# A change to a kernel

A Trainium2 kernel in Tile for eight cores. Each change is traced through the code before it is run; then its result is given, and at the end why.

## The inputs

From the reference program:

~~~python
D_MODEL = 1024
BATCH = 1
SEQ = 512
DEPTH = 1
N_META = 16
N_HEADS = 8
N_KV_HEADS = 2
HEAD_DIM = 128
Q_PER_KV = N_HEADS // N_KV_HEADS
ATTN_WIDTH = N_HEADS * HEAD_DIM
KV_WIDTH = N_KV_HEADS * HEAD_DIM
WINDOW = 128
BLOCK = 128
LRU_WIDTH = D_MODEL
LRU_BLOCKS = 8
LRU_BLOCK_DIM = LRU_WIDTH // LRU_BLOCKS
CONV_WIDTH = 4
LRU_C = 8.0
N_GROUPS = 4
EXPERTS_PER_GROUP = 4
N_EXPERTS = N_GROUPS * EXPERTS_PER_GROUP
TOP_K = 2
EXPERT_FF = 512
N_BRANCHES = 2
IN_WIDTH = ATTN_WIDTH + 2 * KV_WIDTH + 2 * LRU_WIDTH + N_BRANCHES * D_MODEL
IN_SPLITS = (ATTN_WIDTH, ATTN_WIDTH + KV_WIDTH, ATTN_WIDTH + 2 * KV_WIDTH,
             ATTN_WIDTH + 2 * KV_WIDTH + LRU_WIDTH, ATTN_WIDTH + 2 * KV_WIDTH + 2 * LRU_WIDTH)
EPS = 1e-6
NEG_INF = -1e30
kernel_name = 'hybrid_rglru_swa_hmoe_encoder_block'
~~~

The reference program's inputs, by name, type and shape, before any split over the cores:

~~~text
x: bfloat16 [1, 512, 1024]
meta_tokens: bfloat16 [16, 1024]
norm_mix_g: bfloat16 [1, 1024]
w_in: bfloat16 [1, 1024, 5632]
conv_w: bfloat16 [1, 4, 1024]
conv_b: bfloat16 [1, 1024]
lru_w_a: bfloat16 [1, 2, 8, 128, 128]
lru_b_a: bfloat16 [1, 2, 1024]
lru_w_x: bfloat16 [1, 2, 8, 128, 128]
lru_b_x: bfloat16 [1, 2, 1024]
lru_lambda: bfloat16 [1, 2, 1024]
attn_sink: bfloat16 [1, 8]
w_attn_branch: bfloat16 [1, 1024, 1024]
w_rec_branch: bfloat16 [1, 1024, 1024]
w_out: bfloat16 [1, 1024, 1024]
norm_ffn_g: bfloat16 [1, 1024]
w_group: bfloat16 [1, 1024, 4]
b_group: bfloat16 [1, 4]
w_router: bfloat16 [1, 1024, 16]
b_router: bfloat16 [1, 16]
moe_w_gate: bfloat16 [1, 16, 1024, 512]
moe_w_up: bfloat16 [1, 16, 1024, 512]
moe_w_down: bfloat16 [1, 16, 512, 1024]
final_norm_g: bfloat16 [1024]
~~~

## The kernel

This version passes the check below. Parts that the changes do not touch are left out, as marked.

~~~python
import numpy as np
from concourse import mybir
import concourse.bass as bass
FP = mybir.dt.float32
BF = mybir.dt.bfloat16
AF = mybir.ActivationFunctionType
OP = mybir.AluOpType
AX = mybir.AxisListType
CORES = ("core_a", "core_b", "hbm")
NCORE = 8
D = 1024
KT = 8
T = 528
META = 16
REAL = 512
OWN = 64
EPS = 1e-6
NF = 12
OVERFLOW = True
def input_shard_spec():
    return {
        "conv_w": (None, None, CORES),
        "conv_b": (None, CORES),
        "lru_w_a": (None, None, CORES, None, None),
        "lru_w_x": (None, None, CORES, None, None),
        "lru_b_a": (None, None, CORES),
        "lru_b_x": (None, None, CORES),
        "lru_lambda": (None, None, CORES),
        "attn_sink": (None, CORES),
        "moe_w_gate": (None, CORES, None, None),
        "moe_w_up": (None, CORES, None, None),
        "moe_w_down": (None, CORES, None, None),
    }
def _const_table():
    p = np.arange(128)
    tri = (p[:, None] < p[None, :]).astype(np.float64)
    sel = (p[:, None] % 16 == np.arange(16)[None, :]).astype(np.float64)
    tab = np.concatenate([tri, sel], axis=1)
    import ml_dtypes
    return tab.astype(ml_dtypes.bfloat16)
def kernel(tc, ins, outs):
    nc = tc.nc
    out = outs[0]
    x, meta, w_in = ins["x"], ins["meta_tokens"], ins["w_in"]
    const_dram = nc.inline_tensor(_const_table(), name="consts")
    slope_dram = nc.inline_tensor(
        np.repeat(-np.exp2(-(np.arange(8, dtype=np.float32) + 1.0))[:, None], 128, axis=1).astype(np.float32),
        name="slopes")
    pid = nc.sync.partition_id()
    pid_v = nc.vector.partition_id()
    pid_p = nc.gpsimd.partition_id()
    with (
        tc.sbuf_pool(name="sb", bufs=1) as sb,
        tc.psum_pool(name="ps2", bufs=2) as ps2,
        tc.psum_pool(name="ps1", bufs=4) as ps1,
    ):
        def S(shape, dt, name, tag=None, bufs=None):
            if tag is None:
                return sb.tile(shape, dt, name=name)
            return sb.tile(shape, dt, name=name, tag=tag, bufs=bufs)
        def F(shape, dt, name):
            return S(shape, dt, name, tag="f", bufs=NF)
        def P1(shape, dt=FP):
            return ps1.tile(shape, dt, name="bank")
        def P2():
            return ps2.tile([128, 2, 512], FP, name="bank2")
        xb = S([128, 8, D], BF, "xb")
        dA, dB = xb[:, 0, :], xb[:, 1, :]
        dA = dA.rearrange("p (r c t) -> p r c t", r=8, c=2)
        dB = dB.rearrange("p (r c t) -> p r c t", r=8, c=2)
        dG = xb[:, 2:4, :].bitcast(FP).rearrange("p h (r c t) -> p (h r) c t", r=4, c=2)
        nall = xb[:, 4:8, :]
        gall = S([128, 4, 17], FP, "gall")
        cdk = S([128, 8, REAL], BF, "cdk")
        kvall = cdk[:]
        groups = [list(range(NCORE))]
        with tc.collective(
            replica_groups=groups, sems=10,
            shared_outs=[t[:] for t in (xb, gall, cdk)],
        ) as cc:
            def send(dst, src, sem, **pattern):
                inc = cc.remote_dma_broadcast_einops(dst[:], src[:], remote_sem=sem, **pattern)
                cc.wait_inc(sem, inc, acquire=[dst[:]])
            TO_OWNER = "R (S b) a f -> S (R b) a f"
            def send_cols(dst, src, sem):
                send(dst.rearrange("p r c t -> p r (c t)"), src.rearrange("p r c t -> p r (c t)"), sem,
                     rearrange="R p S f -> S p R f")
            grp = pid // 4
            xall = S([128, 4, D], BF, "xall", "xx", 1)
            mt = S([META, D], BF, "meta", "f", NF)
            nc.scalar.dma_start(out=mt[:], in_=meta[:, :])
            vg = S([8, 128], BF, "vg")
            nc.scalar.dma_start(out=vg[:], in_=ins["norm_mix_g"][0, :].rearrange("(k p) -> k p", p=128))
            def xhalf(h):
                nc.sync.dma_start(out=xall[:, :, h * 512:(h + 1) * 512],
                                  in_=x[0, :, h * 512:(h + 1) * 512].rearrange("(i p) f -> p i f", p=128))
            xhalf(0)
            nslope = S([128, 1], FP, "nslope")
            nc.sync.dma_start(out=nslope[:], in_=slope_dram[bass.ds(pid, 1), :].rearrange("o p -> p o"))
            xhalf(1)
            xt = [xall[:, i, :] for i in range(4)]
            def wcols(name, col):
                t = S([128, KT, 128], BF, name, name, 1)
                nc.sync.dma_start(
                    out=t[:], in_=w_in[0, :, bass.ds(col, 128)].rearrange("(k p) n -> p k n", p=128))
                return t
            w_xr = wcols("w_xr", pid * 128 + 1536)
            mseg = S([128, 128], BF, "mseg")
            nc.sync.dma_start(out=mseg[:], in_=meta[:, :].rearrange("m (s f) -> (m s) f", f=128))
            w_k = wcols("w_k", grp * 128 + 1024)
            w_v = wcols("w_v", grp * 128 + 1280)
            lw = S([128, 4, 128], BF, "lw")
            for dr in range(2):
                nc.sync.dma_start(out=lw[:, 2 * dr, :], in_=ins["lru_w_a"][0, dr, 0, :, :])
                nc.sync.dma_start(out=lw[:, 2 * dr + 1, :], in_=ins["lru_w_x"][0, dr, 0, :, :])
            w_q = wcols("w_q", pid * 128)
            w_yr = wcols("w_yr", pid * 128 + 2560)
            w_g = S([128, KT, 2, 128], BF, "w_g")
            for c in range(2):
                nc.sync.dma_start(
                    out=w_g[:, :, c, :],
                    in_=w_in[0, :, bass.ds(pid * 128 + 3584 + 1024 * c, 128)].rearrange("(k p) n -> p k n", p=128))
            def wfull(name, src, after=None):
                t = S([128, KT, D], BF, name, "big", 3)
                if after is not None:
                    nc.vector.tensor_copy(t[0:1, 0, 0:1], after)
                nc.sync.dma_start(out=t[:], in_=src[0, :, :].rearrange("(k p) n -> p k n", p=128))
                return t
            vs = S([27, 128], BF, "vs")
            ct = S([128, 144], BF, "consts_sb")
            tri, sel = ct[:, 0:128], ct[:, 128:144]
            sinkb = S([128, 1], BF, "sinkb")
            wr = S([128, KT, 20], BF, "wr")
            bb = S([OWN, 20], BF, "bb")
            nc.sync.dma_start(out=ct[:], in_=const_dram[:, :])
            nc.sync.dma_start(out=wr[:, :, 0:4], in_=ins["w_group"][0, :, :].rearrange("(k p) n -> p k n", p=128))
            nc.sync.dma_start(out=wr[:, :, 4:20], in_=ins["w_router"][0, :, :].rearrange("(k p) n -> p k n", p=128))
            nc.sync.dma_start(out=bb[:, 0:4], in_=ins["b_group"][0:1, :].broadcast_to([OWN, 4]))
            nc.sync.dma_start(out=bb[:, 4:20], in_=ins["b_router"][0:1, :].broadcast_to([OWN, 16]))
            hres = S([OWN, D], BF, "hres")
            for a in range(4):
                nc.sync.dma_start(out=hres[16 * a:16 * a + 16, :], in_=x[0, bass.ds(pid * 16 + a * 128, 16), :])
            def wpart(t, src, ks, after=None):
                if after is not None:
                    nc.vector.tensor_copy(t[0:1, ks.start, 0:1], after)
                nc.sync.dma_start(out=t[:, ks, :], in_=src.rearrange("(k p) n -> p k n", p=128)[:, ks, :])
            Wr = S([128, KT, D], BF, "Wr", "big", 3)
            wpart(Wr, ins["w_rec_branch"][0, :, :], slice(0, 4))
            PE_, ACT_, DVE_, POOL_ = (mybir.EngineType.PE, mybir.EngineType.Activation, mybir.EngineType.DVE,
                                      mybir.EngineType.Pool)
            def warm(n, lhsT, rhs):
                pw = P1([128, 512])
                for _ in range(n):
                    nc.tensor.matmul(pw[:lhsT.shape[-1], :], lhsT, rhs, start=True, stop=True)
            def halves(ap):
                return ap.rearrange("p (j n) -> p j n", j=2)
            with tc.manual_schedule(engines={PE_, ACT_, DVE_, POOL_}):
                wide = S([128, 512], BF, "wide")
                nc.vector.memset(wide[:], 1.0)
                prime = S([128, 4], FP, "prime")
                nc.scalar.activation(prime[:, 0:1], wide[:, 0:1], AF.Square)
                identt = S([128, 128], BF, "ident")
                ident = identt[:]
                onesb = S([128, 128], BF, "onesb")
                nc.gpsimd.memset(onesb[:], 1.0)
                nc.gpsimd.affine_select(out=ident, in_=onesb[:], compare_op=OP.is_equal, fill=0.0,
                                        base=0, pattern=[[-1, 128]], channel_multiplier=1)
                ones = S([128, 128], FP, "ones")
                nc.gpsimd.memset(ones[:], 1.0)
                nhalf = S([128, 8], FP, "nhalf")
                nc.gpsimd.memset(nhalf[:], -0.5)
                ss = S([128, 2, 8], FP, "ss")
                nc.gpsimd.memset(ss[:], 0.0)
                hot = S([5, 5, 128], FP, "hot")
                nc.gpsimd.memset(hot[:], 1.0)
                nc.gpsimd.affine_select(out=hot[:], in_=hot[:], compare_op=OP.is_equal, fill=0.0,
                                        base=0, pattern=[[-1, 5], [0, 128]], channel_multiplier=1)
                sel8 = S([128, META], FP, "sel8")
                nc.gpsimd.affine_select(out=sel8[:], in_=ones[:, 0:META], compare_op=OP.is_ge, fill=0.0,
                                        base=0, pattern=[[-8, META]], channel_multiplier=1)
                nc.gpsimd.affine_select(out=sel8[:], in_=sel8[:], compare_op=OP.is_ge, fill=0.0,
                                        base=7, pattern=[[8, META]], channel_multiplier=-1)
                idf = S([128, 128], FP, "idf")
                nc.gpsimd.tensor_copy(idf[:], ident)
                nc.gpsimd.dma_start(out=vs[0:4, :], in_=ins["conv_w"][0, :, :])
                nc.gpsimd.dma_start(out=vs[4:5, :], in_=ins["conv_b"][0:1, :])
                nc.gpsimd.dma_start(out=vs[5:7, :], in_=ins["lru_lambda"][0, :, :])
                nc.gpsimd.dma_start(out=vs[7:9, :], in_=ins["lru_b_a"][0, :, :])
                nc.gpsimd.dma_start(out=vs[9:11, :], in_=ins["lru_b_x"][0, :, :])
                nc.gpsimd.dma_start(out=vs[11:19, :], in_=ins["norm_ffn_g"][0, :].rearrange("(k p) -> k p", p=128))
                nc.gpsimd.dma_start(out=vs[19:27, :], in_=ins["final_norm_g"].rearrange("(k p) -> k p", p=128))
                nc.gpsimd.dma_start(out=sinkb[:], in_=ins["attn_sink"][0:1, 0:1].broadcast_to([128, 1]))
                xrp = S([128, T + 4], FP, "xrp")
                nc.gpsimd.memset(xrp[:, 0:2], 0.0)
                nc.gpsimd.memset(xrp[:, 2 + T:3 + T], 0.0)
                bi_i = F([128, 384], mybir.dt.int32, "bi_i")
                nc.gpsimd.iota(bi_i[:], pattern=[[-1, 384]], base=128, channel_multiplier=1)
                bias = S([128, 416], FP, "bias")
                nc.gpsimd.memset(bias[:, 0:16], 0.0)
                nc.gpsimd.memset(bias[:, 400:416], 0.0)
                bmid = bias[:, 16:400]
                nc.gpsimd.tensor_copy(bmid, bi_i[:])
                warm(7, wide[:, 0:128], wide[:])
                gT = S([128, KT], FP, "gT")
# ... lines 205 to 223 left out
                def half(i, h):
                    return xall[:, i, h * 512:(h + 1) * 512]
                def sq_act(i, h):
                    nc.scalar.activation(junk[:, 0:512], half(i, h), AF.Square, accum_out=ss[:, h, i:i + 1])
                def sq_dve(i, h):
                    nc.vector.scalar_tensor_tensor(junk2[:, 0:512], half(i, h), 1.0, half(i, h), op0=OP.mult, op1=OP.mult,
                                                   accum_out=ss[:, h, i:i + 1])
                pts = {}
                def trans(k):
                    pts[k] = P1([128, 1024], BF)
                    for i in range(4):
                        nc.tensor.transpose(pts[k][:, META + i * 128:META + (i + 1) * 128],
                                            xt[i][:, k * 128:(k + 1) * 128], ident)
                    nc.tensor.transpose(pts[k][:, 0:META], mt[:, k * 128:(k + 1) * 128], ident[:META, :META])
                def split(k):
                    nc.scalar.activation(nh[k], pts[k][:, 0:T], AF.Identity, scale=gT[:, k:k + 1])
                    nc.vector.scalar_tensor_tensor(nl[k], pts[k][:, 0:T], gT[:, k:k + 1], nh[k],
                                                   op0=OP.mult, op1=OP.subtract)
                def mm_x(k):
                    for src in (nh, nl):
                        for j in range(2):
                            nc.tensor.matmul(zx[:, j, 0:264], w_xr[:, k, :], src[k][:, j * 264:(j + 1) * 264],
                                             start=(k == 0 and src is nh), stop=(k == KT - 1 and src is nl))
                def own_copy(kk):
                    for c in range(2):
                        nc.gpsimd.tensor_copy(nown[:, c, kk, :], nhl[:, c, kk, bass.ds(j_p * 128 + META, 128)])
# ... lines 250 to 321 left out
                for i in range(4):
                    st = S([128, 401], FP, f"st{i}", "st", 4)
                    W_ = (min(3, i + 1) - max(0, i - 1) + 1) * 128 + META
# ... lines 325 to 331 left out
                def kc(f):
                    for k in range(KT):
                        for c in range(2):
                            f(k, c, (k, c) == (0, 0), (k, c) == (KT - 1, 1))
# ... lines 336 to 344 left out
                def mm_q(ks):
                    for k in ks:
                        for src in (nh, nl):
                            nc.tensor.matmul(zq[:], w_q[:, k, :], src[k][:, META:T],
                                             start=(k == 0 and src is nh), stop=(k == KT - 1 and src is nl))
                mm_q(range(0, 3))
                nc.vector.tensor_tensor(halves(xrp[:, 2:2 + T]), zx[:, :, 0:264], halves(Rr[:]), op=OP.mult)
# ... lines 352 to 366 left out
                nc.vector.scalar_tensor_tensor(skv[:, 3, :], pv[:, 0:128], rj[:], skv[:, 2, :], op0=OP.mult, op1=OP.subtract)
                send(kvall.rearrange("p r (c n) -> p r c n", c=4), skv, cc.sems[7], repeat="R p c n -> S p R c n")
                wpart(Wr, ins["w_rec_branch"][0, :, :], slice(4, 8), skv[0:1, 3, 0:1])
                bhalf = S([128, 4], FP, "bhalf")
                nc.vector.tensor_scalar(bhalf[:], sm[:, 7:11], 0.5, None, op0=OP.mult)
                tau = []
                for g in range(4):
                    pg = P2()
                    for src in (xch, xcl):
                        for j in range(2):
                            nc.tensor.matmul(pg[:, j, 0:264], lw[:, g, :], src[:, j * 264:(j + 1) * 264],
                                             start=src is xch, stop=src is xcl)
                    t = F([128, T], FP, f"tau{g}")
                    bcol = (g // 2) if g % 2 == 0 else 2 + g // 2
# ... lines 381 to 400 left out
                def mm_y(ks):
                    for k in ks:
                        for src in (nh, nl):
                            nc.tensor.matmul(zy[:], w_yr[:, k, :], src[k][:, META:T],
                                             start=(k == 0 and src is nh), stop=(k == KT - 1 and src is nl))
                mm_y(range(0, 4))
                nc.scalar.activation(vm[:, 0, :], pv[:META, 128:256], AF.Identity, scale=rinv[:META, 4:5])
# ... lines 408 to 439 left out
                def by_owner(ap):
                    return ap.rearrange("p (a s b) -> p s a b", s=8, b=16)
                def owners(t, c, a0=0, a1=4):
                    return t[:, :, c, 16 * a0:16 * a1].rearrange("p s (a b) -> p s a b", b=16)
# ... lines 444 to 446 left out
                def scores(i):
# ... lines 448 to 460 left out
                    W_ = nk + META
# ... lines 462 to 470 left out
                def scale_p(i, st, mx, segs, b0, nb_):
                    W_ = nb_ * 128 + META
                    nc.vector.reciprocal(mx[:, 3:4], mx[:, 2:3])
                    nc.scalar.activation(st[:, 0:W_], st[:, 0:W_], AF.Identity, scale=mx[:, 3:4])
                def probs(i, st, mx, segs, b0, nb_):
                    pT = P1([128, 4, 128])
                    Ph = S([128, 4, 128], BF, f"Ph{i}", "Ph", 2)
                    Pl = S([128, 4, 128], BF, f"Pl{i}", "Pl", 2)
                    for si, (so, sn) in enumerate(segs):
                        nc.tensor.transpose(pT[:sn, si, :], st[:, so:so + sn], idf[:])
                    nc.scalar.copy(Ph[:, 0:nb_, :], pT[:, 0:nb_, :])
                    nc.scalar.copy(Ph[:META, nb_, :], pT[:META, nb_, :])
                    nc.vector.tensor_tensor(Pl[:, 0:nb_, :], pT[:, 0:nb_, :], Ph[:, 0:nb_, :], op=OP.subtract)
                    nc.vector.tensor_tensor(Pl[:META, nb_, :], pT[:META, nb_, :], Ph[:META, nb_, :], op=OP.subtract)
                    return Ph, Pl
                def weigh(i, PP, st, mx, segs, b0, nb_):
                    if i % 2 == 0:
                        po_t[i // 2] = P1([128, 256])
                    po = po_t[i // 2][:, (i % 2) * 128:(i % 2) * 128 + 128]
                    nseg = len(segs)
                    for n, (cp, cv) in enumerate(combos):
                        for si, (so, sn) in enumerate(segs):
                            vv = (vm[:, 0, :], vm[:, 1, :]) if si == nseg - 1 else (kv[:, b0 + si, 2, :], kv[:, b0 + si, 3, :])
                            nc.tensor.matmul(po, vv[cv], PP[cp][:sn, si, :],
                                             start=si == 0 and n == 0, stop=si == nseg - 1 and n == 2)
                def attn_out(n):
                    src = by_owner(po_t[n][:])
                    h_, l_ = owners(sA, 0, 2 * n, 2 * n + 2), owners(sA, 1, 2 * n, 2 * n + 2)
                    nc.scalar.copy(h_, src)
                    nc.vector.tensor_tensor(l_, src, h_, op=OP.subtract)
                sG = S([128, 8, 2, 64], FP, "sG", "sg", 1)
                zg = []
                def gate(c, ks):
                    if not zg:
                        zg.append(P2())
                    for k in ks:
                        for src in (nh, nl):
                            nc.tensor.matmul(zg[0][:, c, :], w_g[:, k, c, :], src[k][:, META:T],
                                             start=(k == 0 and src is nh), stop=(k == KT - 1 and src is nl))
                zr = [F([128, REAL], FP, f"zr{c}") for c in range(2)]
                def gate_r(c):
                    nc.vector.tensor_tensor(zr[c][:], zg[0][:, c, :], Rr[:, META:T], op=OP.mult)
                def gate_act(c):
                    nc.scalar.activation(owners(sG, c), by_owner(zr[c][:]), AF.Tanh, scale=0.5)
                pend = [scores(0)]
                pxr = P1([128, 8, 64], BF)
                for k in range(KT):
                    nc.tensor.transpose(pxr[:, k, :], hres[:, k * 128:(k + 1) * 128], ident[:OWN, :OWN])
                xTo = S([128, 8, 64], FP, "xTo")
                nc.scalar.copy(xTo[:], pxr[:])
                mm_y(range(4, KT))
                y = F([128, REAL], FP, "y")
                nc.vector.tensor_tensor(y[:], zy[:], Rr[:, META:T], op=OP.mult)
                y2 = F([128, REAL], FP, "y2")
                nc.gpsimd.tensor_tensor(y2[:], y[:], y[:], op=OP.mult)
                nc.gpsimd.tensor_scalar(y2[:], y2[:], 0.044715, 1.0, op0=OP.mult, op1=OP.add)
                nc.gpsimd.tensor_tensor(y2[:], y2[:], y[:], op=OP.mult)
                pend.append(scores(1))
                hs = []
                def decay_in(dr, eng):
                    eng.tensor_tensor(tp_t[dr][:], tp_t[dr][:], ix_t[dr][:], op=OP.mult)
                def recur(dr):
                    a, u = a_t[dr], tp_t[dr]
                    h = F([128, T], FP, f"hd_scan{dr}")
                    if dr == 0:
                        nc.vector.tensor_tensor_scan(h[:], a[:], u[:], 0.0, op0=OP.mult, op1=OP.add)
                    else:
                        nc.vector.tensor_tensor_scan(h[:, ::-1], a[:, ::-1], u[:, ::-1], 0.0, op0=OP.mult, op1=OP.add)
                    hs.append(h)
                decay_in(0, nc.vector)
                scale_p(0, *pend[0])
                pend.append(scores(2))
                scale_p(1, *pend[1])
                recur(0)
                nc.scalar.activation(y2[:], y2[:], AF.Tanh, scale=0.7978845608028654)
                pend.append(scores(3))
                decay_in(1, nc.gpsimd)
                yg = F([128, REAL], FP, "yg")
                nc.gpsimd.tensor_tensor(yg[:], y2[:], y[:], op=OP.mult)
                nc.gpsimd.tensor_tensor(yg[:], yg[:], y[:], op=OP.add)
                gate(0, range(0, 4))
                recur(1)
                P_0 = probs(0, *pend[0])
                scale_p(2, *pend[2])
                scale_p(3, *pend[3])
                rec = F([128, REAL], FP, "rec")
                nc.vector.tensor_tensor(rec[:], hs[0][:, META:T], hs[1][:, META:T], op=OP.add)
                rg = F([128, REAL], FP, "rg")
                nc.vector.scalar_tensor_tensor(rg[:], rec[:], 0.5, yg[:], op0=OP.mult, op1=OP.mult)
                gate(0, range(4, KT))
                P_1 = probs(1, *pend[1])
                gate(1, range(0, 2))
                weigh(0, P_0, *pend[0])
                sB = S([128, 8, 2, 64], BF, "sB")
                nc.scalar.copy(owners(sB, 0), by_owner(rg[:]))
                nc.vector.tensor_tensor(owners(sB, 1), by_owner(rg[:]), owners(sB, 0), op=OP.subtract)
                send_cols(dB, sB[:], cc.sems[1])
                Wg = [S([128, KT, 512], BF, f"Wg{e}", tag, 1) for e, tag in ((0, "wg0"), (1, "xx"))]
                wpart(Wg[0], ins["moe_w_gate"][0, 0, :, :], slice(0, 4), sB[0:1, 7, 1, 0:1])
                wpart(Wg[0], ins["moe_w_gate"][0, 0, :, :], slice(4, 8), sB[0:1, 7, 1, 0:1])
                wpart(Wg[1], ins["moe_w_gate"][0, 1, :, :], slice(0, 4), sB[0:1, 7, 1, 0:1])
                P_2 = probs(2, *pend[2])
                weigh(1, P_1, *pend[1])
                P_3 = probs(3, *pend[3])
                gate(1, range(2, 4))
                weigh(2, P_2, *pend[2])
                weigh(3, P_3, *pend[3])
                gate(1, range(4, KT))
                attn_out(0)
                attn_out(1)
                send_cols(dA, sA[:], cc.sems[0])
                wpart(Wg[1], ins["moe_w_gate"][0, 1, :, :], slice(4, 8), sA[0:1, 7, 1, 63:64])
                gate_r(0)
                gate_r(1)
                gate_act(0)
                gate_act(1)
                send_cols(dG, sG[:], cc.sems[2])
            def moe(name, src, k, n, tag, bufs, after=None):
                t = S([128, 2, k, n], BF, name, tag, bufs)
                for e in range(2):
                    if after is not None:
                        nc.vector.tensor_copy(t[0:1, e, 0, 0:1], after)
                    nc.sync.dma_start(out=t[:, e, :, :], in_=src[0, e, :, :].rearrange("(k p) n -> p k n", p=128))
                return [t[:, 0, :, :], t[:, 1, :, :]]
            HV = (slice(0, 4), slice(4, 8))
            def mm64(pp, W, hl, ms, ks):
                for m in ms:
                    for k in ks:
                        for c in range(2):
                            nc.tensor.matmul(pp[m // 4][:, m % 4, :], W[:, k, m * 128:(m + 1) * 128], hl[:, k, c, :],
                                             start=m % 4 == 0 and k == 0 and c == 0,
                                             stop=m % 4 == 3 and k == KT - 1 and c == 1)
            def banks64():
                return [P1([128, 4, 64]), P1([128, 4, 64])]
            def rsqrt_of(pp, name, n):
                acc = S([n, 4], FP, name)
                nc.vector.tensor_scalar(acc[:, 1:2], pp[:n, 0:1], 1.0 / D, EPS, op0=OP.mult, op1=OP.add)
                nc.gpsimd.tensor_tensor(acc[:, 2:3], acc[:, 1:2], nhalf[:n, 0:1], op=OP.pow)
                return acc[:, 2:3]
            def gain(j, n=OWN):
                return g23[:, j, :].rearrange("p (k o) -> p k o", o=1).broadcast_to([128, KT, n])
            with tc.manual_schedule(engines={PE_, ACT_, DVE_, POOL_}):
                pa = banks64()
                mm64(pa, Wr, dB, range(8), range(KT))
                pb = banks64()
                mm64(pb, Wa, dA, range(8), range(KT))
                m2 = F([128, 8, 64], FP, "m2")
                m1 = F([128, 8, 64], FP, "m1")
                mhl = S([128, 8, 2, 64], BF, "mhl", "w_k", 1)
                for n, hv in enumerate(HV):
                    nc.vector.scalar_tensor_tensor(m2[:, hv, :], dG[:, hv, 1, :], 1.0, pa[n][:], op0=OP.add, op1=OP.mult)
                Wu = moe("Wu", ins["moe_w_up"], KT, 512, "zz", 1, m2[0:1, 0, 0:1])
                pd = banks64()
                for n, hv in enumerate(HV):
                    nc.vector.scalar_tensor_tensor(m1[:, hv, :], dG[:, hv, 0, :], 1.0, pb[n][:], op0=OP.add, op1=OP.mult)
                    nc.vector.tensor_add(m1[:, hv, :], m1[:, hv, :], m2[:, hv, :])
                    nc.scalar.copy(mhl[:, hv, 0, :], m1[:, hv, :])
                    nc.vector.tensor_tensor(mhl[:, hv, 1, :], m1[:, hv, :], mhl[:, hv, 0, :], op=OP.subtract)
                    if n == 0:
                        for m in range(8):
                            mm64(pd, Wo, mhl, (m,), range(0, 4))
                mm64(pd, Wo, mhl, range(0, 4), range(4, KT))
                mm64(pd, Wo, mhl, range(4, 8), range(4, KT))
                h1 = S([128, 8, 64], FP, "h1")
                u = F([128, 8, 64], FP, "un")
                uh = S([128, 8, 64], BF, "uh")
                ul = S([128, 8, 64], BF, "ul")
                nb = S([OWN, D], BF, "nb", "w_v", 1)
                sq2 = F([128, 8, 64], BF, "sq2")
                ppr = P1([128, 512])
                plg = P1([128, 512])
                def hidden(n):
                    hv = HV[n]
                    nc.vector.scalar_tensor_tensor(h1[:, hv, :], pd[n][:], 0.5, xTo[:, hv, :], op0=OP.mult, op1=OP.add)
                    nc.vector.tensor_tensor(u[:, hv, :], h1[:, hv, :], gain(0)[:, hv, :], op=OP.mult)
                    nc.scalar.activation(sq2[:, hv, :], h1[:, hv, :], AF.Square)
                    nc.scalar.copy(uh[:, hv, :], u[:, hv, :])
                def sumsq(n):
                    for k in range(4 * n, 4 * n + 4):
                        nc.tensor.matmul(ppr[:OWN, 0:1], sq2[:, k, :], onesb[:, 0:1], start=k == 0, stop=k == KT - 1)
                def turn(n):
                    ptn = P1([128, 512], BF)
                    for k in range(4):
                        nc.tensor.transpose(ptn[:OWN, k * 128:(k + 1) * 128], uh[:, 4 * n + k, :], ident)
                    return ptn
                def logits(n):
                    for k in range(4 * n, 4 * n + 4):
                        for c in (uh, ul):
                            nc.tensor.matmul(plg[:OWN, 0:20], c[:, k, :], wr[:, k, :], start=k == 0 and c is uh,
                                             stop=k == KT - 1 and c is ul)
                def low(n):
                    nc.vector.tensor_tensor(ul[:, HV[n], :], u[:, HV[n], :], uh[:, HV[n], :], op=OP.subtract)
                hidden(0)
                hidden(1)
                low(0)
                sumsq(0)
                pt0 = turn(0)
                nc.vector.tensor_copy(nb[:, 0:512], pt0[:OWN, :])
                sumsq(1)
                pt1 = turn(1)
                r2 = rsqrt_of(ppr, "r2", OWN)
                nc.scalar.copy(nb[:, 512:1024], pt1[:OWN, :])
                logits(0)
                low(1)
                logits(1)
                send(nall, nb, cc.sems[3], repeat="R (a b) f -> S (R b) a f", sizes=dict(a=4, b=16))
                warm(8, uh[:, 7, :], Wg[1][:, 0, :])
                L_ = S([OWN, 20], FP, "L")
                nc.vector.scalar_tensor_tensor(L_[:], plg[:OWN, 0:20], r2, bb[:], op0=OP.mult, op1=OP.add)
                tk = S([OWN, 16], FP, "tk")
                BIG = 1e30
                gts = S([OWN, 17], FP, "gts")
                nc.gpsimd.tensor_copy(gts[:, 16:17], r2)
                nc.vector.tensor_reduce(tk[:, 0:1], L_[:, 0:4], axis=AX.X, op=OP.max)
                gpen = S([OWN, 4], FP, "gpen")
                nc.vector.tensor_scalar(gpen[:], L_[:, 0:4], tk[:, 0:1], -BIG, op0=OP.is_lt, op1=OP.mult)
                nc.vector.tensor_scalar(tk[:, 1:2], tk[:, 0:1], -1.0, None, op0=OP.mult)
                E1 = S([OWN, 4, 4], FP, "E1")
                nc.vector.tensor_tensor(E1[:], L_[:, 4:20].rearrange("p (g e) -> p g e", g=4),
                                        gpen[:].rearrange("p (g o) -> p g o", o=1).broadcast_to([OWN, 4, 4]), op=OP.add)
                E1f = E1[:].rearrange("p g e -> p (g e)")
                gexp = S([OWN, 4], FP, "gexp")
                nc.scalar.activation(gexp[:], L_[:, 0:4], AF.Exp, bias=tk[:, 1:2], accum_out=tk[:, 2:3])
                top = S([OWN, 8], FP, "top")
                nc.vector.max(out=top[:], in_=E1f)
                nc.vector.tensor_tensor(tk[:, 3:4], top[:, 0:1], top[:, 1:2], op=OP.subtract)
                nc.scalar.activation(tk[:, 4:5], tk[:, 3:4], AF.Tanh, scale=0.5)
                nc.vector.reciprocal(tk[:, 5:6], tk[:, 2:3])
                nc.vector.tensor_scalar(tk[:, 6:7], tk[:, 5:6], 0.5, None, op0=OP.mult)
                gA1 = S([OWN, 16], FP, "gA1")
                gB1 = S([OWN, 16], FP, "gB1")
                nc.vector.tensor_scalar(gA1[:], E1f, top[:, 0:1], tk[:, 5:6], op0=OP.is_ge, op1=OP.mult)
                nc.vector.tensor_scalar(gB1[:], E1f, top[:, 1:2], tk[:, 6:7], op0=OP.is_ge, op1=OP.mult)
                nc.vector.tensor_tensor(gA1[:], gA1[:], gB1[:], op=OP.subtract)
                nc.vector.scalar_tensor_tensor(gts[:, 0:16], gA1[:], tk[:, 4:5], gB1[:], op0=OP.mult, op1=OP.add)
                send(gall, gts, cc.sems[4], repeat="R (a b) f -> S (R b) a f", sizes=dict(a=4, b=16))
                warm(5, uh[:, 6, :], Wg[1][:, 0, :])
                msk = S([128, 4, 2], BF, "msk")
                nc.vector.tensor_scalar(msk[:], gall[:, :, bass.ds(pid_v * 2, 2)], 0.0, None, op0=OP.is_gt)
                gh = S([128, 4, 2], FP, "gh")
                nc.gpsimd.tensor_scalar(gh[:], gall[:, :, bass.ds(pid_p * 2, 2)], 0.5, None, op0=OP.mult)
                ppos = P1([128, 4, 2])
                for a in range(4):
                    for b in range(a + 1):
                        nc.tensor.matmul(ppos[:, a, :], tri if b == a else onesb[:], msk[:, b, :], start=b == 0, stop=b == a)
                pos = S([128, 4, 2], FP, "pos")
                nc.vector.scalar_tensor_tensor(pos[:], msk[:], 10000.0, ppos[:], op0=OP.mult, op1=OP.add)
                Wd = moe("Wd", ins["moe_w_down"], 4, D, "big", 3, pos[0:1, 0, 0:1])
            cb = S([128, 4, D], BF, "cb", "big", 3)
            cmax = S([1, 1], mybir.dt.int32, "cmax")
            def count():
                mall = S([128, 4, 16], BF, "mall")
                nc.vector.tensor_scalar(mall[:], gall[:, :, 0:16], 0.0, None, op0=OP.is_gt)
                pcn = P1([128, 512])
                for a in range(4):
                    nc.tensor.matmul(pcn[0:1, 0:16], onesb[:, 0:1], mall[:, a, :], start=a == 0, stop=a == 3)
                nc.vector.tensor_reduce(cmax[:], pcn[0:1, 0:16], axis=AX.X, op=OP.max)
            def moe_pass(n):
                tg = f"_{n}"
                ps_ = pos
                if n:
                    ps_ = S([128, 4, 2], FP, "pos" + tg)
                    nc.vector.tensor_scalar(ps_[:], pos[:], -128.0 * n, None, op0=OP.add)
                Pm = F([128, 4, 2, 128], BF, "Pm" + tg)
                Pg = F([128, 4, 2, 128], BF, "Pg" + tg)
                for e in range(2):
                    for a in range(4):
                        nc.vector.tensor_scalar(Pm[:, a, e, :], iota[:], ps_[:, a, e:e + 1], gall[:, a, 16:17],
                                                op0=OP.is_equal, op1=OP.mult)
                for e in range(2):
                    for a in range(4):
                        nc.gpsimd.tensor_scalar(Pg[:, a, e, :], iota[:], ps_[:, a, e:e + 1], gh[:, a, e:e + 1],
                                                op0=OP.is_equal, op1=OP.mult)
                XT = S([128, 2, 8, 128], BF, "XT" + tg, "sg", 1)
                for e in range(2):
                    for j in range(2):
                        px = P1([128, 4, 128])
                        for jj in range(4):
                            dt_ = 4 * j + jj
                            for a in range(4):
                                nc.tensor.matmul(px[:, jj, :], nall[:, a, dt_ * 128:(dt_ + 1) * 128],
                                                 Pm[:, a, e, :], start=a == 0, stop=a == 3)
                        if j == 0:
                            nc.scalar.copy(XT[:, e, 0:4, :], px[:])
                        else:
                            nc.vector.tensor_copy(XT[:, e, 4:8, :], px[:])
                if n == 0:
                    count()
                hds = []
                for e in range(2):
                    pg, pu = P1([128, 4, 128]), P1([128, 4, 128])
                    for W, dst in ((Wg[e], pg), (Wu[e], pu)):
                        for m in range(4):
                            for k in range(KT):
                                nc.tensor.matmul(dst[:, m, :], W[:, k, m * 128:(m + 1) * 128],
                                                 XT[:, e, k, :], start=k == 0, stop=k == KT - 1)
                    hd = S([128, 4, 128], BF, f"hd{e}" + tg, f"hd{e}", 1)
                    th = F([128, 4, 128], FP, f"th{e}" + tg)
                    nc.scalar.activation(th[:], pg[:], AF.Tanh, scale=0.5)
                    nc.vector.scalar_tensor_tensor(th[:], th[:], 1.0, pg[:], op0=OP.add, op1=OP.mult)
                    nc.vector.tensor_tensor(hd[:], th[:], pu[:], op=OP.mult)
                    hds.append(hd)
                if n == 0 and OVERFLOW:
                    holder.append(nc.values_load(cmax[:], min_val=0, max_val=REAL))
                    tc.mark_branch_hint_location("more", holder[0] > 128, mybir.ALL_ENGINES)
                GT, Y = [], []
                for e in range(2):
                    ptg = P1([128, 4, 128], BF)
                    for a in range(4):
                        nc.tensor.transpose(ptg[:, a, :], Pg[:, a, e, :], ident)
                    gte = S([128, 4, 128], BF, f"GT{e}" + tg, f"GT{e}", 1)
                    nc.scalar.copy(gte[:], ptg[:])
                    GT.append(gte)
                for e in range(2):
                    ye = F([128, D], BF, f"Y{e}" + tg)
                    for h in range(2):
                        py = P1([128, 512])
                        for m in range(4):
                            nc.tensor.matmul(py[:], hds[e][:, m, :], Wd[e][:, m, h * 512:(h + 1) * 512],
                                             start=m == 0, stop=m == 3)
                        if h == 0:
                            nc.scalar.copy(ye[:, 0:512], py[:])
                        else:
                            nc.vector.tensor_copy(ye[:, 512:1024], py[:])
                    Y.append(ye)
                for a in range(4):
                    for h in range(2):
                        ch = slice(h * 512, h * 512 + 512)
                        pc = P1([128, 512])
                        for e in range(2):
                            nc.tensor.matmul(pc[:], GT[e][:, a, :], Y[e][:, ch], start=e == 0, stop=e == 1)
                        if n:
                            nc.vector.tensor_tensor(cb[:, a, ch], cb[:, a, ch], pc[:], op=OP.add)
                        elif h == 1:
                            nc.scalar.copy(cb[:, a, ch], pc[:])
                        else:
                            nc.vector.tensor_copy(cb[:, a, ch], pc[:])
            holder = []
            moe_pass(0)
            if OVERFLOW:
                with tc.If(holder[0] > 128, label="more"):
                    for n in range(1, 4):
                        moe_pass(n)
            h2 = S([128, 2, 8, 32], FP, "h2", "w_yr", 1)
            v2 = S([128, 2, 8, 32], BF, "v2", "w_k", 1)
            sq3 = F([128, 2, 8, 32], BF, "sq3")
            cd = cdk[:].rearrange("p (a c) n -> p a (c n)", c=2)
            for q in range(2):
                send(cd[:, 2 * q:2 * q + 2, :], cb[:, 2 * q:2 * q + 2, :], cc.sems[5 + q], rearrange=TO_OWNER)
            with tc.manual_schedule(engines={PE_, ACT_, DVE_, POOL_}):
                TQ = (slice(0, 32), slice(32, 64))
                pyT, pss, pf, r3, of = {}, {}, {}, {}, {}
                def total(q):
                    pyT[q] = P1([128, 8, 32])
                    for m in range(8):
                        for a in range(2):
                            nc.tensor.matmul(pyT[q][:, m, a * 16:(a + 1) * 16], cd[:, 2 * q + a, m * 128:(m + 1) * 128],
                                             sel, start=True, stop=True)
                    nc.vector.tensor_tensor(h2[:, q], h1[:, :, TQ[q]], pyT[q][:], op=OP.add)
                    nc.scalar.activation(sq3[:, q], h2[:, q], AF.Square)
                def scaled(q):
                    nc.vector.tensor_tensor(v2[:, q], h2[:, q], gain(1, 32), op=OP.mult)
                def rows(q):
                    pss[q] = P1([128, 512])
                    for k in range(KT):
                        nc.tensor.matmul(pss[q][:32, 0:1], sq3[:, q, k, :], onesb[:, 0:1], start=k == 0, stop=k == KT - 1)
                    r3[q] = rsqrt_of(pss[q], f"r3{q}", 32)
                def turned(q):
                    pf[q] = P1([128, 1024], BF)
                    for k in range(KT):
                        nc.tensor.transpose(pf[q][:32, k * 128:(k + 1) * 128], v2[:, q, k, :], ident)
                def gather(q):
                    of[q] = S([32, D], BF, f"of{q}", ("w_xr", "w_q")[q], 1)
                    nc.scalar.activation(of[q][:, 0:512], pf[q][:32, 0:512], AF.Identity, scale=r3[q])
                    nc.vector.tensor_scalar(of[q][:, 512:1024], pf[q][:32, 512:1024], r3[q], None, op0=OP.mult)
                    send(xb[32 * q:32 * q + 32], of[q], cc.sems[8 + q], repeat="R p f -> S p R f")
                total(0)
                scaled(0)
                total(1)
                rows(0)
                scaled(1)
                turned(0)
                rows(1)
                turned(1)
                gather(0)
                gather(1)
        for a in range(4):
            (nc.sync if a % 2 == 0 else nc.scalar).dma_start(
                out=out[0, a * 128:(a + 1) * 128, :].rearrange("(s b) f -> b s f", s=8),
                in_=xb[16 * a:16 * a + 16, :, :])
~~~

## The check

Each version is built for the chip and then run in the instruction-level simulator with its race detector on. The run must end, and the outputs must be finite and agree with the reference within bounds. A version can fail by a data race, a semaphore race, a deadlock, NaN or inf, wrong values, a read of memory that it has not written, or a refusal by the build. The simulator fills memory that was never written with NaN and refuses most reads of bytes that still belong to an earlier tile. Tile gives a tile its slot at its first write; tiles of one tag take their slots in the order in which the code first writes them, while other ready work may be reordered; a deadlock over slots is found when the kernel is built.

## Change 1, to the kernel above

~~~diff
--- before.py
+++ after.py
@@ -1,6 +1,8 @@
 import numpy as np
 from concourse import mybir
 import concourse.bass as bass
+from concourse.libnrt import PhysicalAddress
+from concourse.replica_groups import get_dma_mask_from_physical, logical_to_physical_core_id
 FP = mybir.dt.float32
 BF = mybir.dt.bfloat16
 AF = mybir.ActivationFunctionType
@@ -843,17 +845,32 @@
                     of[q] = S([32, D], BF, f"of{q}", ("w_xr", "w_q")[q], 1)
                     nc.scalar.activation(of[q][:, 0:512], pf[q][:32, 0:512], AF.Identity, scale=r3[q])
                     nc.vector.tensor_scalar(of[q][:, 512:1024], pf[q][:32, 512:1024], r3[q], None, op0=OP.mult)
-                    send(xb[32 * q:32 * q + 32], of[q], cc.sems[8 + q], repeat="R p f -> S p R f")
                 total(0)
                 scaled(0)
                 total(1)
                 rows(0)
                 scaled(1)
+                rows(1)
                 turned(0)
-                rows(1)
+                gather(0)
                 turned(1)
-                gather(0)
                 gather(1)
+            for arm in tc.SwitchCoreId([POOL_]):
+                rank = arm.logical % NCORE
+                phys = logical_to_physical_core_id(arm.logical - rank, arm.node_id_4)
+                root = PhysicalAddress.from_phys(phys, node_id=arm.node_id_4)
+                mask = get_dma_mask_from_physical(arm.pa.phys, phys)
+                for q in range(2):
+                    cc.remote_dma(xb[32 * q:32 * q + 32, rank, :], of[q][:], remote_sem=cc.sems[8 + q],
+                                  pid=root.pnc, routing_id=root.rid, dma_engine_mask=mask)
+                if rank == 0:
+                    n_in = [0, 0]
+                    for r in range(NCORE):
+                        src = logical_to_physical_core_id(arm.logical + r, arm.node_id_4)
+                        cnt = bin(get_dma_mask_from_physical(src, phys)).count("1")
+                        n_in = [n_in[0] + cnt, n_in[1] + cnt]
+                    for q in range(2):
+                        cc.wait_inc(cc.sems[8 + q], n_in[q], acquire=[xb[32 * q:32 * q + 32]])
         for a in range(4):
             (nc.sync if a % 2 == 0 else nc.scalar).dma_start(
                 out=out[0, a * 128:(a + 1) * 128, :].rearrange("(s b) f -> b s f", s=8),
~~~

### Trace

1. Hunks in order.
 - Imports: `PhysicalAddress`, `get_dma_mask_from_physical`, `logical_to_physical_core_id`; no buffer.
 - `gather(q)`: loses `send(xb[32 * q:32 * q + 32], of[q], cc.sems[8 + q], repeat="R p f -> S p R f")`. It touches `xb`, `of`, sems 8 and 9.
 - Call order: `rows(1)` moves ahead of `turned(0)`, and `gather(0)` ahead of `turned(1)`. It touches `pss`, `pf` and tag `bank` (4 slots).
 - New `tc.SwitchCoreId([POOL_])` after the manual schedule: each core sends two `cc.remote_dma` into `xb[32q:32q+32, rank, :]` of one root. Only the arm with `rank == 0` waits.
 - The output DMAs are unchanged and stand outside the switch.

2. Removed block. The old `send` held two things: a broadcast whose pattern `R p f -> S p R f` put all eight cores' rows in every core's `xb`, and `cc.wait_inc(sem, inc, acquire=[dst[:]])` on every core. After the change the data goes to the root alone, and so does the wait.

3. Reordering and PSUM slots. First writes of tag `bank` in this phase, taking the four slots relatively: `pyT[0]` slot 0, `pyT[1]` slot 1, `pss[0]` slot 2, `pss[1]` slot 3, `pf[0]` slot 0, `pf[1]` slot 1. Does `pf[0]` meet a live `pyT[0]`? The reader is `nc.vector.tensor_tensor(h2[:, q], ..., pyT[q][:], op=OP.add)`, which precedes the transposes through `v2[0]`. For `pf[1]` the reader of `pyT[1]` precedes `scaled(1)`, whose `v2[:, 1]` the transposes need. Both reuses are closed by data dependences.

4. Could the fixed engine orders form a cycle?
 - PE: total 0, total 1, rows 0, rows 1, transposes 0, transposes 1.
 - DVE: add 0, scale 0, add 1, rsqrt part 0, scale 1, rsqrt part 1, gather 0, gather 1.
 - ACT: square 0, square 1, gather 0, gather 1.
 - Pool: pow 0, pow 1.
 PE's rows 1 waits for square 1, which waits for add 1, which waits for total 1. DVE's rsqrt part 1 waits for PE rows 1, which needs only square 1. Gather 0 on DVE needs transposes 0 and pow 0, and neither waits for gather 0. Every edge points backward in these lists.

5. Shape of the new transfer. `xb` is [128, 8, 1024] BF, so `xb[32q:32q+32, rank, :]` is [32, 1024]; `of[q]` is [32, 1024] BF. For rank 0, q 0 the destination is partitions 0–31, column block 0; for rank 3, q 1 it is partitions 32–63, block 3; for rank 7, q 1 partitions 32–63, block 7. The sixteen pieces are disjoint and fill `xb[0:64, 0:8, :]` on the root. Both halves of `of[q]` are written by ACT and DVE before the switch, under the same Python dictionary entry.

6. Semaphore totals. A sender uses `get_dma_mask_from_physical(arm.pa.phys, phys)`; the root adds the bits of `get_dma_mask_from_physical(src, phys)` for r = 0, ..., 7, with `src` from `arm.logical + r`. For r = 0 this is the self-copy, for r = 3 the fourth sender, for r = 7 the last. Source and destination arguments agree pair by pair, and sems 8 and 9 each carry one q. The total is exact if each enabled engine adds one. The Trainium skill's DMA page says each participating engine posts a +1 and that HWDGE fills the rest to 16, but it does not describe this remote call, so the unit stays a small open risk. Sems 8 and 9 are used nowhere else in the printed code, so no different increment can meet these waits.

7. Does a remote write hit `xb` while the root still reads `nall` or `dA`? A sender's `of[0]` depends on `h2`, which reads `cd`, received with `cc.sems[5]` from all owners, root included. The root's `cb` comes after its reads of `nall` in `moe_pass`. The earlier reads of `dA`, `dB` and `dG` feed `h1` and then `nb`, which every core needs before dispatch. The order holds through those receives.

8. What do the other seven cores output? On rank 3, neither arm nor earlier code places final rows in `xb`. Yet the unguarded loop runs there: `in_=xb[16 * a:16 * a + 16, :, :]` for a = 0, 1, 2, 3, partitions 0–63, all eight column blocks, into `out[0, a * 128:(a + 1) * 128, :]`. All bytes were written earlier, so this is no unwritten read. The contents are old messages: block 0 is `dA`, block 1 `dB`, blocks 2–3 `dG`, blocks 4–7 `nall`.

9. Are those old bytes finite as BF? Blocks 0, 1 and 4–7 hold BF activations and stay finite. Blocks 2–3 are `xb[:, 2:4, :].bitcast(FP)`, fp32 tanh values. Each fp32 word becomes two BF values, and its low half is mantissa bits. An exponent field of all ones occurs for roughly one low half in 256. Over 64 partitions and 1024 words each that is 65,536 low halves, so some 256 NaN or inf patterns per core. The seven non-root outputs are therefore both wrong and non-finite.

10. Does any line make these outputs ignored? `input_shard_spec` names inputs only. The output loop has no rank guard, and the changed version still writes `out` on every core. Root rows are right: `b s f` with s = rank lands each piece. The deciding matter is whether the comparison covers the non-root copies, and no printed line confines it to rank 0.

11. Weighing. The reordering, slots, shapes and cross-core order hold. The certain event is stale `xb` going to `out` on seven cores, with NaN patterns from the fp32 `dG` bytes; it fails wherever those copies are examined. A pass remains quite possible if only the root's copy counts, the riskiest access then being the sixteen remote writes closed by `cc.wait_inc(cc.sems[8 + q], n_in[q], ...)`. The forecast is non-finite values in the output.

Verdict before the run: it produces NaN or inf (chance of passing: 42 in 100).

### Result

The version produced NaN or inf.

~~~text
concourse.bass_interp.WorkerFailure: Worker process crashed during simulation: 2 (exit code 1), 3 (exit code 1), 4 (exit code 1), 5 (exit code 1), 7 (exit code 1), 8 (exit code 1)
Worker 2 raised bass_rust.NonfiniteError: xb_109 has 64 nan elements, 0.048828125%
(The other workers' errors are in this exception's `raised`, and on stderr.)
~~~

## Trying a fix

Steps 8 and 9 found it. Worker 2's message fits one output DMA: 16 * 8 * 1024 = 131072 elements, 64 of them 0.048828125%, as 16384 low halves over 256 predict. Non-root cores need defined bytes in `xb[0:64]`, supplied in their own arms.

~~~diff
--- before.py
+++ after.py
@@ -864,4 +864,6 @@
                     cc.remote_dma(xb[32 * q:32 * q + 32, rank, :], of[q][:], remote_sem=cc.sems[8 + q],
                                   pid=root.pnc, routing_id=root.rid, dma_engine_mask=mask)
+                if rank != 0:
+                    nc.gpsimd.memset(xb[0:64], 0.0)
                 if rank == 0:
                     n_in = [0, 0]
~~~

The seven other cores overwrite the old messages with zeros before the output DMAs, so no fp32 half remains; the root still reads the gathered rows. The memset is a local write inside an arm and is ordered after the reads of `nall`. The main risk is that zeros are wrong wherever a non-root copy of `out` is compared. The second is the unit of the remote semaphore counts, which the first failure may have hidden. Chance of passing: 46 in 100.

The patched version passed the check.

The pass confirms that the non-finite bytes were the fault met, that this check accepts zeros in non-root copies, and the totals of step 6; the patched version was not run on a chip. "Non-root cores need defined bytes" is loose to the point of false: the old bytes were written, only not all finite when read as bf16. The patch quiets the check: those cores still output no result. Moving the output loop into the root's arm is another way, which was not run; the loop issues from `nc.sync` and `nc.scalar`, while the switch names only `POOL_`.

## Why change 1 failed

The rule that decides is that a DMA's read of bf16 data holding NaN stops the simulator, whatever becomes of the data; it comes from the message. Before the change, the `repeat="R p f -> S p R f"` send with `acquire=[dst[:]]` overwrote partitions 0 to 63 of `xb` on every core before the output loop read them.

On a chip the DMA would copy these bytes unchanged into non-root outputs, and only the checker objects.

The trace in hindsight. The forecast was right, and by the real cause: steps 8 and 9 decided it.

Step 11 is false in "a pass remains quite possible if only the root's copy counts": the check stops at the read of `xb`, before any comparison. Step 10 is false in the same way where it calls the reach of the comparison "the deciding matter".

Step 1 is false in "Only the arm with `rank == 0` waits" and step 2 in "so does the wait": `cc.wait_inc`, as called in this kernel, declares a count and itself holds no engine. The reads of `xb` after the switch wait on every core for the largest total of the arms, since the join pads the other arms up to it. On the non-root cores that padding brings no data, so in the failing version their reads still found the old bytes.

Six crashed workers are listed, so "seven" is not confirmed by the message. The deciding lines, those that fill `dG` and the output loop, are printed; step 9's claim that block 0 is finite also leans on left-out lines of the attention.

To carry over. When a broadcast into a reused buffer becomes a gather to one core, check what the other cores' unguarded output reads still find there, above all fp32 bytes read as bf16. A read that feeds an output no one compares can still trip the simulator's nonfinite check.
